# A change to a kernel

A Trainium2 kernel in Tile. Each change is traced through the code before it is run; then its result is given, and at the end why.

## The inputs

From the reference program:

~~~python
D_MODEL = 1024
BATCH = 1
SEQ = 2048
DEPTH = 1
HEAD_DIM = 64
DIFF_WIDTH = D_MODEL // 2
N_DIFF_HEADS = DIFF_WIDTH // (2 * HEAD_DIM)
SB_WIDTH = D_MODEL - DIFF_WIDTH
N_SB_HEADS = SB_WIDTH // HEAD_DIM
MIX_WIDTH = DIFF_WIDTH + SB_WIDTH
D_FF = 4 * D_MODEL
Q_BLOCK = 128
EPS = 1e-6
LAMBDA_STD = 0.1
kernel_name = "hymba_diffattn_stickbreaking_sqrelu"
_first_inputs = setup_inputs
_narrow_inputs = setup_inputs
_drawn_inputs = setup_inputs
def setup_inputs(seed: int = 0) -> dict:
    key = jax.random.key(seed)
    ks = jax.random.split(key, 14)
    f32 = jnp.float32
    n = jax.random.normal
    return {
        "x": n(ks[0], (BATCH, SEQ, D_MODEL), f32),
        "attn_norm": 1.0 + 0.02 * n(ks[1], (DEPTH, D_MODEL), f32),
        "w_in": n(ks[2], (DEPTH, D_MODEL, 3 * MIX_WIDTH), f32) * D_MODEL ** -0.5,
        "lambda_q1": LAMBDA_STD * n(ks[3], (DEPTH, HEAD_DIM), f32),
        "lambda_k1": LAMBDA_STD * n(ks[4], (DEPTH, HEAD_DIM), f32),
        "lambda_q2": LAMBDA_STD * n(ks[5], (DEPTH, HEAD_DIM), f32),
        "lambda_k2": LAMBDA_STD * n(ks[6], (DEPTH, HEAD_DIM), f32),
        "diff_subln": 1.0 + 0.02 * n(ks[7], (DEPTH, 2 * HEAD_DIM), f32),
        "sb_subln": 1.0 + 0.02 * n(ks[8], (DEPTH, HEAD_DIM), f32),
        "w_out": n(ks[9], (DEPTH, MIX_WIDTH, D_MODEL), f32) * MIX_WIDTH ** -0.5,
        "mlp_norm": 1.0 + 0.02 * n(ks[10], (DEPTH, D_MODEL), f32),
        "w_up": n(ks[11], (DEPTH, D_MODEL, D_FF), f32) * D_MODEL ** -0.5,
        "w_down": n(ks[12], (DEPTH, D_FF, D_MODEL), f32) * D_FF ** -0.5,
        "final_norm": 1.0 + 0.02 * n(ks[13], (D_MODEL,), f32),
    }
def setup_inputs(seed=0):
    import zlib
    import numpy as np
    out = dict(_first_inputs(seed))
    spreads = {}
    factors = {'lambda_q1': 4.452,
     'lambda_k1': 3.228,
     'lambda_q2': 8.0,
     'diff_subln': 5.945,
     'sb_subln': 5.279,
     'mlp_norm': 3.765,
     'final_norm': 2.734}
    for name, (base, spread) in spreads.items():
        noise = np.random.default_rng([zlib.crc32(name.encode()), seed]).standard_normal(out[name].shape)
        drawn = base * np.exp(spread * noise) if base else spread * noise
        out[name] = __import__('jax').numpy.asarray(drawn.astype(out[name].dtype))
    for name, factor in factors.items():
        out[name] = (out[name] * factor).astype(out[name].dtype)
    return out
def setup_inputs(seed=0):
    out = dict(_narrow_inputs(seed))
    wider = {'lambda_q2': 12.0, 'diff_subln': 4.01, 'sb_subln': 4.01, 'final_norm': 3.07}
    for name, times in wider.items():
        mean = out[name].mean()
        out[name] = (mean + times * (out[name] - mean)).astype(out[name].dtype)
    return out
def setup_inputs(seed=0):
    import zlib
    import numpy as np
    out = dict(_drawn_inputs(seed))
    spreads = {}
    factors = {'lambda_q2': 8.0}
    for name, (base, spread) in spreads.items():
        noise = np.random.default_rng([zlib.crc32(name.encode()), seed]).standard_normal(out[name].shape)
        drawn = base * np.exp(spread * noise) if base else spread * noise
        out[name] = __import__('jax').numpy.asarray(drawn.astype(out[name].dtype))
    for name, factor in factors.items():
        out[name] = (out[name] * factor).astype(out[name].dtype)
    return out
~~~

## The kernel

This version passes the check below.

~~~python
import math
from contextlib import ExitStack
import concourse.bass as bass
import concourse.tile as tile
from concourse import mybir
from concourse._compat import with_exitstack
F32 = mybir.dt.float32
F32R = mybir.dt.float32r
BF16 = mybir.dt.bfloat16
ACTF = mybir.ActivationFunctionType
ALU = mybir.AluOpType
AX = mybir.AxisListType
PSUM = bass.MemoryType.PSUM
DRAM = bass.MemoryType.DRAM
P = 128
S = 2048
D = 1024
DFF = 4096
HD = 64
NB = 4
BW = 512
NQ = BW // P
KD = D // P
EPS = 1e-6
LAM_INIT = 0.8 - 0.6 * math.exp(-0.3 * 0)
NDIFF = 4
NSB = 8
@with_exitstack
def layer_kernel(ctx: ExitStack, tc: tile.TileContext, a: dict, out: bass.AP):
    nc = tc.nc
    vec, act, pool, pe, sp = nc.vector, nc.scalar, nc.gpsimd, nc.tensor, nc.sync
    const = ctx.enter_context(tc.tile_pool(name="const", bufs=1))
    dram = ctx.enter_context(tc.tile_pool(name="scratch", bufs=1, space=DRAM))
    psp = ctx.enter_context(tc.tile_pool(name="psp", bufs=2, space=PSUM))
    xp = ctx.enter_context(tc.tile_pool(name="xp", bufs=1))
    wp = ctx.enter_context(tc.tile_pool(name="wp", bufs=1))
    tiny = ctx.enter_context(tc.tile_pool(name="tiny", bufs=4))
    def dma(out, in_):
        f = [x.bitcast(F32) if x.dtype == F32R else x for x in (out, in_)]
        sp.dma_start(out=f[0], in_=f[1])
    def ps(tag, bufs=2):
        return psp.tile([P, BW], F32, tag=tag, name=tag, bufs=bufs)
    tmp_ctx = ExitStack()
    tmp_ = tmp_ctx.enter_context(tc.tile_pool(name="setup", bufs=1))
    ident = const.tile([P, P], F32, name="ident")
    dma(ident, a["ident"])
    maskf = tmp_.tile([P, P], F32, name="maskf")
    dma(maskf, a["mask"])
    offs = const.tile([P, NDIFF, NB], F32, name="offs")
    dma(offs, a["offs"])
    g_diff0 = const.tile([P, 1], F32, name="g_diff0")
    dma(g_diff0, a["diff_subln"].rearrange("o p -> p o"))
    g_sb = const.tile([P, 1], F32, name="g_sb")
    for i in range(2):
        dma(g_sb[i * HD:(i + 1) * HD], a["sb_subln"].rearrange("o p -> p o"))
    lqk = tmp_.tile([P, 4, HD], F32, name="lqk")
    for i, n in enumerate(("lambda_q1", "lambda_k1", "lambda_q2", "lambda_k2")):
        dma(lqk[:, i], a[n].to_broadcast([P, HD]))
    rows0 = tmp_.tile([2 * (NDIFF + 1), BW], F32, name="rows0")
    dma(rows0, a["rows"].rearrange("h r q -> (h r) q"))
    identb = const.tile([P, P], BF16, name="identb")
    vec.tensor_copy(out=identb, in_=ident)
    mask = const.tile([P, P], BF16, name="mask")
    vec.tensor_copy(out=mask, in_=maskf)
    ones2 = const.tile([P, 2], F32, name="ones2")
    pool.memset(ones2, 1.0)
    oneh = const.tile([P, 2], F32, name="oneh")
    pool.memset(oneh, 0.0)
    pool.memset(oneh[0:HD, 0:1], 1.0)
    pool.memset(oneh[HD:P, 1:2], 1.0)
    mhalf = const.tile([P, 1], F32, name="mhalf")
    pool.memset(mhalf, -0.5)
    g_diff = const.tile([P, 1], F32, name="g_diff")
    vec.tensor_scalar(out=g_diff, in0=g_diff0, scalar1=1.0 - LAM_INIT, scalar2=None, op0=ALU.mult)
    lprod = tmp_.tile([P, 2, HD], F32, name="lprod")
    lsum = const.tile([P, 2], F32, name="lsum")
    vec.tensor_tensor(out=lprod, in0=lqk[:, 0::2], in1=lqk[:, 1::2], op=ALU.mult)
    vec.tensor_reduce(out=lsum, in_=lprod, axis=AX.X, op=ALU.add)
    lexp = const.tile([P, 2], F32, name="lexp")
    act.activation(out=lexp, in_=lsum, func=ACTF.Exp)
    neglam = const.tile([P, 1], F32, name="neglam")
    vec.tensor_tensor(out=neglam, in0=lexp[:, 1:2], in1=lexp[:, 0:1], op=ALU.subtract)
    vec.tensor_scalar(out=neglam, in0=neglam, scalar1=-LAM_INIT, scalar2=None, op0=ALU.add)
    rowsr = tmp_.tile([2 * (NDIFF + 1), BW], F32R, name="rowsr")
    vec.tensor_copy(out=rowsr, in_=rows0)
    d_rows = dram.tile([NDIFF + 1, 2, BW], F32R, name="d_rows")
    dma(d_rows.rearrange("h r q -> (h r) q"), rowsr)
    tmp_ctx.close()
    def dt(name, shape, dtype=F32R):
        return dram.tile(shape, dtype, name=name)
    d_qk = {}
    for nm, nh in (("dq", 8), ("dk", 8), ("sq", 8), ("sk", 8)):
        for h in range(nh):
            for b in range(NB):
                d_qk[nm, h, b] = dt(f"d_{nm}{h}_{b}", [P, BW])
    d_dv = [dt(f"d_dv{b}", [NQ, P, NDIFF * 2 * P]) for b in range(NB)]
    d_sv = [dt(f"d_sv{b}", [NQ, P, NSB * 2 * HD]) for b in range(NB)]
    d_mx = {(b, g, i): dt(f"d_mx{b}_{g}_{i}", [P, BW]) for b in range(NB) for g in range(KD) for i in range(2)}
    d_h = {(b, i): dt(f"d_h{b}_{i}", [P, D], F32) for b in range(NB) for i in range(NQ)}
    def hi_pool(out, in_):
        pool.tensor_scalar(out=out, in0=in_, scalar1=1.0, scalar2=0.0, op0=ALU.mult, op1=ALU.add)
    def split_w(src, hi_eng, lo_eng):
        raw = wp.tile([P, D], F32, tag="wr", name="wr", bufs=2)
        dma(raw, src)
        wh = wp.tile([P, D], F32R, tag="wh", name="wh", bufs=4)
        wl = wp.tile([P, D], F32R, tag="wl", name="wl", bufs=4)
        if hi_eng == "act":
            act.activation(out=wh, in_=raw, func=ACTF.Copy)
        elif hi_eng == "vec":
            vec.tensor_copy(out=wh, in_=raw)
        else:
            hi_pool(wh, raw)
        eng = vec if lo_eng == "vec" else pool
        eng.tensor_tensor(out=wl, in0=raw, in1=wh.bitcast(F32), op=ALU.subtract)
        return wh, wl
    def rstd_of(ss, n, width, st):
        v = tiny.tile([P, 8], F32, tag=f"rv{st}", name="rv")
        vec.tensor_scalar(out=v[:, :width], in0=ss, scalar1=1.0 / n, scalar2=EPS, op0=ALU.mult, op1=ALU.add)
        r = tiny.tile([P, 8], F32, tag=f"rr{st}", name="rr")
        pool.tensor_tensor(out=r[:, :width], in0=v[:, :width], in1=mhalf.to_broadcast([P, width]), op=ALU.pow)
        return r
    def gain_row(pl, name):
        g = pl.tile([P, D], F32, name=f"g_{name}")
        src = a[name] if len(a[name].shape) == 2 else a[name].rearrange("(o d) -> o d", o=1)
        dma(g, src.to_broadcast([P, D]))
        return g
    def tmp4k(dtype=F32):
        return xp.tile([P, D], dtype, tag="tmp", name="tmp", bufs=2)
    def norm_T(load, gain, th, tl):
        for i in range(NQ):
            x = load(i)
            y = tmp4k()
            ss = tiny.tile([P, 1], F32, tag="ss", name="ss")
            act.activation(out=y, in_=x, func=ACTF.Square, accum_out=ss)
            r = rstd_of(ss, D, 1, "x")
            vec.scalar_tensor_tensor(out=y, in0=x, scalar=r[:, 0:1], in1=gain, op0=ALU.mult, op1=ALU.mult)
            for kh in range(KD // 4):
                t = ps("d")
                for k in range(4):
                    pe.transpose(out=t[:, k * P:(k + 1) * P], in_=y[:, (4 * kh + k) * P:(4 * kh + k + 1) * P],
                                 identity=ident)
                tt = t.rearrange("p (k s) -> p k s", k=4)
                hi = th[:, 4 * kh:4 * kh + 4, i * P:(i + 1) * P]
                act.activation(out=hi, in_=tt, func=ACTF.Copy)
                vec.tensor_tensor(out=tl[:, 4 * kh:4 * kh + 4, i * P:(i + 1) * P], in0=tt, in1=hi.bitcast(F32),
                                  op=ALU.subtract)
    def x_halves():
        return (qp.tile([P, KD, BW], F32R, tag="xh", name="xh", bufs=1),
                qp.tile([P, KD, BW], F32R, tag="xl", name="xl", bufs=1))
    def load_x(b):
        def f(i):
            t = xp.tile([P, D], F32, tag="x", name="x", bufs=2)
            dma(t, a["x"][b * BW + i * P:b * BW + (i + 1) * P, :])
            return t
        return f
    def emit_qkv(b):
        xh, xl = x_halves()
        norm_T(load_x(b), g_attn, xh, xl)
        for e in (list(range(4)) + list(range(4, 8)) + [-1] + list(range(12, 16)) + list(range(16, 20)) + [-2]):
            if e < 0:
                emit_v(b, xh, xl, e == -1)
                continue
            wh, wl = split_w(a["w_qk"][e], "pool", "pool")
            d = ps("d")
            n = 0
            for k in range(KD):
                for w, x in ((wh, xh), (wh, xl), (wl, xh)):
                    pe.matmul(out=d, lhsT=w[:, k * P:(k + 1) * P], rhs=x[:, k], start=n == 0, stop=n == 3 * KD - 1)
                    n += 1
            nm = ("dq", "dk", None, "sq", "sk")[e // 4]
            scale = 0.125 if nm in ("dq", "sq") else 1.0
            hi = qp.tile([P, BW], F32R, tag="eh", name="eh", bufs=2)
            lo = qp.tile([P, BW], F32R, tag="el", name="el", bufs=2)
            act.activation(out=hi, in_=d, func=ACTF.Copy, scale=scale)
            vec.scalar_tensor_tensor(out=lo, in0=d, scalar=scale, in1=hi.bitcast(F32),
                                     op0=ALU.mult, op1=ALU.subtract)
            for j in range(2):
                t = d_qk[nm, 2 * (e % 4) + j, b]
                dma(t[0:HD], hi[j * HD:(j + 1) * HD])
                dma(t[HD:P], lo[j * HD:(j + 1) * HD])
    def emit_v(b, xh, xl, diff):
        ws = [split_w(a["w_v"][0 if diff else 1, kk], "pool", "pool") for kk in range(4)]
        for i in range(NQ):
            d = ps("d")
            n = 0
            for k in range(KD):
                wh, wl = ws[k // 2]
                c = slice((k % 2) * BW, (k % 2 + 1) * BW)
                for x, w in ((xh, wh), (xl, wh), (xh, wl)):
                    pe.matmul(out=d, lhsT=x[:, k, i * P:(i + 1) * P], rhs=w[:, c], start=n == 0, stop=n == 3 * KD - 1)
                    n += 1
            nh, w = (NDIFF, P) if diff else (NSB, HD)
            v = tmp4k(F32R)
            vv = v.rearrange("p (h t e) -> p h t e", h=nh, t=2)
            dd = d.rearrange("p (h e) -> p h e", h=nh)
            act.activation(out=vv[:, :, 0], in_=dd, func=ACTF.Copy)
            vec.tensor_tensor(out=vv[:, :, 1], in0=dd, in1=vv[:, :, 0].bitcast(F32), op=ALU.subtract)
            dma((d_dv if diff else d_sv)[b][i], v)
    E_BUFS = 18
    def etile():
        return ap_.tile([P, BW], F32, tag="e", name="e", bufs=E_BUFS)
    def fin():
        return ap_.tile([P, BW], F32, tag="fin", name="fin", bufs=4)
    def halves_of(t, w):
        hT = ap_.tile([P, BW], F32R, tag="hT", name="hT", bufs=3)
        lT = ap_.tile([P, BW], F32R, tag="lT", name="lT", bufs=3)
        act.activation(out=hT[:, :w], in_=t[:, :w], func=ACTF.Copy)
        vec.tensor_tensor(out=lT[:, :w], in0=t[:, :w], in1=hT[:, :w].bitcast(F32), op=ALU.subtract)
        return hT, lT
    def head_norm(o, sq, onesel, nh, n, gain, b, grp):
        st = ps("pt")
        for i in range(NQ):
            pe.matmul(out=st[:, 2 * i:2 * i + 2], lhsT=sq[:, i * P:(i + 1) * P], rhs=onesel, start=True, stop=True)
        r = rstd_of(st[:, 0:2 * NQ], n, 2 * NQ, "h")
        rb = fin().rearrange("p (i h e) -> p i h e", i=NQ, h=2)
        vec.tensor_copy(out=rb, in_=r.rearrange("p (i h o) -> p i h o", h=2, o=1).to_broadcast([P, NQ, 2, HD]))
        rt = ps("pt")
        for i in range(NQ):
            pe.transpose(out=rt[:, i * P:(i + 1) * P], in_=rb[:, i].rearrange("p h e -> p (h e)"), identity=ident)
        vec.scalar_tensor_tensor(out=o, in0=o, scalar=gain, in1=rt, op0=ALU.mult, op1=ALU.mult)
        hi = ap_.tile([P, BW], F32R, tag="mh", name="mh", bufs=1)
        lo = ap_.tile([P, BW], F32R, tag="ml", name="ml", bufs=1)
        hi_pool(hi, o)
        pool.tensor_tensor(out=lo, in0=o, in1=hi.bitcast(F32), op=ALU.subtract)
        dma(d_mx[b, grp, 0], hi)
        dma(d_mx[b, grp, 1], lo)
    def emit_diff(h, b):
        nch = NB - b
        qa, qb = [], []
        for m in range(2):
            src = d_qk["dq", 2 * h + m, b]
            t = ap_.tile([P, BW], F32R, tag=f"qa{m}", name=f"qa{m}", bufs=2)
            dma(t[0:HD], src[0:HD])
            dma(t[HD:P], src[0:HD])
            qa.append(t)
            t = ap_.tile([P, BW], F32R, tag=f"qb{m}", name=f"qb{m}", bufs=2)
            dma(t[0:HD], src[HD:P])
            dma(t[HD:HD + 2], d_rows[h])
            qb.append(t)
        def load_k(c):
            ks = []
            for m in range(2):
                src = d_qk["dk", 2 * h + m, c]
                ka = ap_.tile([P, BW], F32R, tag=f"ka{m}", name=f"ka{m}", bufs=2)
                dma(ka, src)
                kb = ap_.tile([P, BW], F32R, tag=f"kb{m}", name=f"kb{m}", bufs=2)
                dma(kb[0:HD], src[0:HD])
                dma(kb[HD:HD + 2], d_rows[NDIFF])
                ks.append((ka, kb))
            return ks
        def load_v(c):
            t = ap_.tile([P, NQ, 2 * P], F32R, tag="v", name="vd", bufs=2)
            dma(t, d_dv[c][:, :, h * 2 * P:(h + 1) * 2 * P].rearrange("i p e -> p i e"))
            return t
        o = ps("o", 1)
        for g in range(NQ // 2):
            negm = tiny.tile([P, 2, 2, NB], F32, tag="negm", name="negm", bufs=2)
            l = tiny.tile([P, 2, 2, NB], F32, tag="l", name="l", bufs=2)
            e = {}
            for cc in range(nch):
                ks = load_k(b + cc)
                for i2 in range(2):
                    i = 2 * g + i2
                    c0 = i * P if cc == 0 else 0
                    for m in range(2):
                        s = ps("s", 3)
                        qs = slice(i * P, (i + 1) * P)
                        ka, kb = ks[m]
                        pe.matmul(out=s[:, c0:], lhsT=qb[m][0:HD + 2, qs], rhs=kb[0:HD + 2, c0:], start=True, stop=False)
                        pe.matmul(out=s[:, c0:], lhsT=qa[m][:, qs], rhs=ka[:, c0:], start=False, stop=cc > 0)
                        if cc == 0:
                            pe.matmul(out=s[:, c0:c0 + P], lhsT=identb, rhs=mask, start=False, stop=True)
                        nm = negm[:, i2, m, cc:cc + 1]
                        vec.tensor_reduce(out=nm, in_=s[:, c0:], axis=AX.X, op=ALU.max, negate=True)
                        t = etile()
                        act.activation(out=t[:, c0:], in_=s[:, c0:], func=ACTF.Exp, bias=nm,
                                       accum_out=l[:, i2, m, cc:cc + 1])
                        e[cc, i2, m] = t
            gam = tiny.tile([P, 2, 2, NB], F32, tag="gam", name="gam", bufs=2)
            rl = tiny.tile([P, 2, 2, 1], F32, tag="rl", name="rl", bufs=2)
            if nch > 1:
                nm = negm[:, :, :, 0:nch].rearrange("p i m c -> p (i m) c")
                ll = l[:, :, :, 0:nch].rearrange("p i m c -> p (i m) c")
                gg = gam[:, :, :, 0:nch].rearrange("p i m c -> p (i m) c")
                rr = rl.rearrange("p i m c -> p (i m) c")
                mm = tiny.tile([P, 4, 1], F32, tag="mm", name="mm", bufs=2)
                vec.tensor_tensor(out=nm, in0=nm, in1=offs[:, h:h + 1, 0:nch].to_broadcast([P, 4, nch]), op=ALU.add)
                vec.tensor_reduce(out=mm[:, :, 0], in_=nm, axis=AX.X, op=ALU.min)
                vec.tensor_tensor(out=nm, in0=nm, in1=mm.to_broadcast([P, 4, nch]), op=ALU.subtract)
                act.activation(out=gg, in_=nm, func=ACTF.Exp, scale=-1.0)
                vec.tensor_tensor(out=ll, in0=ll, in1=gg, op=ALU.mult)
                vec.tensor_reduce(out=rr[:, :, 0], in_=ll, axis=AX.X, op=ALU.add)
                vec.reciprocal(out=rl, in_=rl)
                vec.tensor_scalar(out=rl[:, :, 1], in0=rl[:, :, 1], scalar1=neglam, scalar2=None, op0=ALU.mult)
                vec.tensor_tensor(out=gg, in0=gg, in1=rr.to_broadcast([P, 4, nch]), op=ALU.mult)
            else:
                vec.reciprocal(out=gam[:, :, :, 0], in_=l[:, :, :, 0])
                vec.tensor_scalar(out=gam[:, :, 1, 0], in0=gam[:, :, 1, 0], scalar1=neglam, scalar2=None, op0=ALU.mult)
            first = True
            for cc in range(nch):
                vt = load_v(b + cc)
                for i2 in range(2):
                    c0 = (2 * g + i2) * P if cc == 0 else 0
                    p1, p2 = e[cc, i2, 0], e[cc, i2, 1]
                    pool.tensor_scalar(out=p2[:, c0:], in0=p2[:, c0:], scalar1=gam[:, i2, 1, cc:cc + 1], scalar2=0.0,
                                       op0=ALU.mult, op1=ALU.add)
                    vec.scalar_tensor_tensor(out=p1[:, c0:], in0=p1[:, c0:], scalar=gam[:, i2, 0, cc:cc + 1],
                                             in1=p2[:, c0:], op0=ALU.mult, op1=ALU.add)
                for kp in (1, 0):
                    see = [(kt, 2 if cc > 0 else min(2, kt - 2 * g + 1)) for kt in (2 * kp + 1, 2 * kp)]
                    see = [(kt, n) for kt, n in see if n > 0]
                    if not see:
                        continue
                    t = ps("pt")
                    w = 0
                    for kt, n in see:
                        for i2 in range(n):
                            pe.transpose(out=t[:, w:w + P], in_=e[cc, i2, 0][:, kt * P:(kt + 1) * P], identity=ident)
                            w += P
                    hT, lT = halves_of(t, w)
                    w = 0
                    for kt, n in see:
                        dst = o[:, g * 2 * P:g * 2 * P + n * P]
                        last = cc == nch - 1 and kp == 0 and kt == see[-1][0] or (cc == 0 and nch == 1 and kt == 2 * g)
                        for j, (vs, pt) in enumerate(((0, hT), (P, hT), (0, lT))):
                            pe.matmul(out=dst, lhsT=vt[:, kt, vs:vs + P], rhs=pt[:, w:w + n * P],
                                      start=first, stop=last and j == 2)
                            first = False
                        w += n * P
        osb = fin()
        act.activation(out=osb, in_=o, func=ACTF.Copy)
        sq = fin()
        act.activation(out=sq, in_=o, func=ACTF.Square)
        head_norm(osb, sq, ones2, 1, P, g_diff, b, h)
    def emit_sb(h, b, osb):
        nch = NB - b
        src = d_qk["sq", h, b]
        qa = ap_.tile([P, BW], F32R, tag=f"qa{h % 2}", name="sqa", bufs=2)
        qb = ap_.tile([P, BW], F32R, tag=f"qb{h % 2}", name="sqb", bufs=2)
        for j in range(2):
            dma(qa[j * HD:(j + 1) * HD], src[0:HD])
            dma(qb[j * HD:(j + 1) * HD], src[HD:P])
        o = ps("o", 1)
        rprev = [None] * NQ
        for cc in range(nch):
            ka = ap_.tile([P, BW], F32R, tag=f"ka{h % 2}", name="ska", bufs=2)
            dma(ka, d_qk["sk", h, b + cc])
            vt = ap_.tile([P, NQ, P], F32R, tag="v", name="vs", bufs=2)
            dma(vt, d_sv[b + cc][:, :, h * P:(h + 1) * P].rearrange("i p e -> p i e"))
            w = []
            for i in range(NQ):
                c0 = i * P if cc == 0 else 0
                qs = slice(i * P, (i + 1) * P)
                s = ps("s", 3)
                pe.matmul(out=s[:, c0:], lhsT=qa[:, qs], rhs=ka[:, c0:], start=True, stop=False)
                pe.matmul(out=s[:, c0:], lhsT=qb[:, qs], rhs=ka[:, c0:], start=False, stop=True)
                t = etile()
                act.activation(out=t[:, c0:], in_=s[:, c0:], func=ACTF.Tanh, scale=0.5)
                pool.tensor_scalar(out=t[:, c0:], in0=t[:, c0:], scalar1=-0.5, scalar2=0.5, op0=ALU.mult, op1=ALU.add)
                if cc == 0:
                    pool.affine_select(out=t[:, c0:c0 + P], in_=t[:, c0:c0 + P], pattern=[[1, P]],
                                       compare_op=ALU.is_gt, fill=1.0, base=0, channel_multiplier=-1)
                r = etile()
                last = rprev[i][:, BW - 1:BW] if cc else 1.0
                vec.tensor_tensor_scan(out=r[:, c0:], data0=t[:, c0:], data1=t[:, c0:], initial=last,
                                       op0=ALU.mult, op1=ALU.bypass)
                eng = pool if i % 2 else vec
                eng.tensor_tensor(out=t[:, c0 + 1:], in0=r[:, c0:BW - 1], in1=r[:, c0 + 1:], op=ALU.subtract)
                if cc:
                    pool.tensor_tensor(out=t[:, 0:1], in0=last, in1=r[:, 0:1], op=ALU.subtract)
                else:
                    pool.tensor_scalar(out=t[:, c0:c0 + 1], in0=r[:, c0:c0 + 1], scalar1=-1.0, scalar2=1.0,
                                       op0=ALU.mult, op1=ALU.add)
                rprev[i] = r
                w.append(t)
            for kt in reversed(range(NQ)):
                n = kt + 1 if cc == 0 else NQ
                t = ps("pt")
                for i in range(n):
                    pe.transpose(out=t[:, i * P:(i + 1) * P], in_=w[i][:, kt * P:(kt + 1) * P], identity=ident)
                hT, lT = halves_of(t, n * P)
                for j, pt in enumerate((hT, lT)):
                    pe.matmul(out=o[:, :n * P], lhsT=vt[:, kt], rhs=pt[:, :n * P],
                              start=cc == 0 and kt == NQ - 1 and j == 0, stop=cc == nch - 1 and kt == 0 and j == 1)
        lo = fin()
        act.activation(out=lo[0:HD], in_=o[HD:P], func=ACTF.Copy)
        r0 = (h % 2) * HD
        vec.tensor_tensor(out=osb[r0:r0 + HD], in0=o[0:HD], in1=lo[0:HD], op=ALU.add)
    def emit_attention(b):
        for h in range(NDIFF):
            emit_diff(h, b)
        for hp in range(NSB // 2):
            osb = fin()
            emit_sb(2 * hp, b, osb)
            emit_sb(2 * hp + 1, b, osb)
            sq = fin()
            act.activation(out=sq, in_=osb, func=ACTF.Square)
            head_norm(osb, sq, oneh, 2, HD, g_sb, b, NDIFF + hp)
    def emit_out(b):
        xh, xl = x_halves()
        for k in range(KD):
            dma(xh[:, k], d_mx[b, k, 0])
            dma(xl[:, k], d_mx[b, k, 1])
        for dh in range(2):
            ws = [split_w(a["w_out"][dh, kk], "pool", "pool") for kk in range(4)]
            for i in range(NQ):
                d = ps("d")
                n = 0
                for k in range(KD):
                    wh, wl = ws[k // 2]
                    c = slice((k % 2) * BW, (k % 2 + 1) * BW)
                    for x, w in ((xh, wh), (xl, wh), (xh, wl)):
                        pe.matmul(out=d, lhsT=x[:, k, i * P:(i + 1) * P], rhs=w[:, c],
                                  start=n == 0, stop=n == 3 * KD - 1)
                        n += 1
                x = tmp4k()[:, :BW]
                r0 = b * BW + i * P
                dma(x, a["x"][r0:r0 + P, dh * BW:(dh + 1) * BW])
                vec.tensor_tensor(out=x, in0=x, in1=d, op=ALU.add)
                dma(d_h[b, i][:, dh * BW:(dh + 1) * BW], x)
    with tc.tile_pool(name="qkv", bufs=1) as qp, tc.tile_pool(name="attn", bufs=2) as ap_:
        g_attn = gain_row(ap_, "attn_norm")
        for b in (3, 2, 1, 0):
            emit_qkv(b)
            emit_attention(b)
        for b in (3, 2, 1, 0):
            emit_out(b)
    G = 2
    def emit_mlp(bs):
        nb = len(bs)
        xs, accs = [], []
        for b in bs:
            acc = []
            def load(i):
                t = mp.tile([P, D], F32, tag="acc", name="acc", bufs=8)
                dma(t, d_h[b, i])
                acc.append(t)
                return t
            th = mp.tile([P, KD, BW], F32R, tag="mxh", name="mxh", bufs=2)
            tl = mp.tile([P, KD, BW], F32R, tag="mxl", name="mxl", bufs=2)
            norm_T(load, g_mlp, th, tl)
            xs.append((th, tl))
            accs.append(acc)
        for f0 in range(0, DFF // P, G):
            us, wd = {}, {}
            for f in range(f0, f0 + G):
                wh, wl = split_w(a["w_up"][f], "act", "pool")
                for j in range(nb):
                    th, tl = xs[j]
                    z = ps("d")
                    n = 0
                    for k in range(KD):
                        for w, x in ((wh, th), (wh, tl), (wl, th)):
                            pe.matmul(out=z, lhsT=w[:, k * P:(k + 1) * P], rhs=x[:, k], start=n == 0, stop=n == 3 * KD - 1)
                            n += 1
                    r = mp.tile([P, BW], F32, tag="r", name="ur", bufs=2)
                    act.activation(out=r, in_=z, func=ACTF.Relu)
                    u = mp.tile([P, BW], F32, tag="u", name="u", bufs=2)
                    vec.tensor_tensor(out=u, in0=r, in1=z, op=ALU.mult)
                    uh = mp.tile([P, BW], F32R, tag="uh", name="uh", bufs=nb * G + 2)
                    ul = mp.tile([P, BW], F32R, tag="ul", name="ul", bufs=nb * G + 2)
                    act.activation(out=uh, in_=u, func=ACTF.Copy)
                    vec.tensor_tensor(out=ul, in0=u, in1=uh.bitcast(F32), op=ALU.subtract)
                    us[f, j] = uh, ul
                wd[f] = split_w(a["w_down"][f], "act", "pool")
            for j in range(nb):
                for i in range(NQ):
                    for dh in range(2):
                        y = ps("s", 3) if (i * 2 + dh) % 2 else ps("pt")
                        n = 0
                        for f in range(f0, f0 + G):
                            uh, ul = us[f, j]
                            wh, wl = wd[f]
                            c = slice(dh * BW, (dh + 1) * BW)
                            for u, w in ((uh, wh), (ul, wh), (uh, wl)):
                                pe.matmul(out=y, lhsT=u[:, i * P:(i + 1) * P], rhs=w[:, c],
                                          start=n == 0, stop=n == 3 * G - 1)
                                n += 1
                        t = accs[j][i][:, dh * BW:(dh + 1) * BW]
                        vec.tensor_tensor(out=t, in0=t, in1=y, op=ALU.add)
        for j, b in enumerate(bs):
            for i in range(NQ):
                t = accs[j][i]
                y = tmp4k()
                ss = tiny.tile([P, 1], F32, tag="ss", name="ss")
                act.activation(out=y, in_=t, func=ACTF.Square, accum_out=ss)
                r = rstd_of(ss, D, 1, "x")
                vec.scalar_tensor_tensor(out=y, in0=t, scalar=r[:, 0:1], in1=g_fin, op0=ALU.mult, op1=ALU.mult)
                r0 = b * BW + i * P
                dma(out[r0:r0 + P, :], y)
    with tc.tile_pool(name="mlp", bufs=2) as mp:
        g_mlp = gain_row(mp, "mlp_norm")
        g_fin = gain_row(mp, "final_norm")
        emit_mlp((3, 2))
        emit_mlp((1, 0))
def kernel(**inputs):
    import numpy as np
    import concourse.bacc as bacc
    from concourse.bass_utils import run_bass_kernel_spmd
    def c(v):
        return np.ascontiguousarray(v)
    g = {k: np.asarray(v) for k, v in inputs.items()}
    w_in = g["w_in"][0]
    f32 = np.float32
    q = np.arange(BW, dtype=f32)
    rows = np.zeros((NDIFF + 1, 2, BW), f32)
    offs = np.zeros((P, NDIFF, NB), f32)
    for h in range(NDIFF):
        slope = 2.0 ** (-8.0 * (h + 1) / NDIFF)
        rows[h, 0] = slope * q
        rows[h, 1] = -slope
        offs[:, h] = slope * BW * np.arange(NB)
    rows[NDIFF, 0] = 1.0
    rows[NDIFF, 1] = q
    arrays = {
        "x": c(g["x"][0, ::-1]),
        "w_qk": c(w_in.reshape(KD, P, 24, P).transpose(2, 1, 0, 3).reshape(24, P, D)),
        "w_v": c(np.stack([w_in[:, 1024:1536], w_in[:, 2560:3072]]).reshape(2, 4, 2, P, BW)
                 .transpose(0, 1, 3, 2, 4).reshape(2, 4, P, D)),
        "w_out": c(g["w_out"][0].reshape(4, 2, P, 2, BW).transpose(3, 0, 2, 1, 4).reshape(2, 4, P, D)),
        "w_up": c(g["w_up"][0].reshape(KD, P, DFF // P, P).transpose(2, 1, 0, 3).reshape(DFF // P, P, D)),
        "w_down": c(g["w_down"][0].reshape(DFF // P, P, D)),
        "ident": np.eye(P, dtype=f32),
        "mask": np.where(np.arange(P)[None, :] < np.arange(P)[:, None], f32(-1e30), f32(0)).astype(f32),
        "offs": offs,
        "rows": rows,
    }
    for n in ("attn_norm", "lambda_q1", "lambda_k1", "lambda_q2", "lambda_k2", "diff_subln", "sb_subln",
              "mlp_norm", "final_norm"):
        arrays[n] = c(g[n])
    nc = bacc.Bacc("TRN2", target_bir_lowering=False, num_devices=1)
    aps = {k: nc.dram_tensor(k, v.shape, mybir.dt.from_np(v.dtype), kind="ExternalInput").ap()
           for k, v in arrays.items()}
    out = nc.dram_tensor("out", (S, D), F32, kind="ExternalOutput").ap()
    with tile.TileContext(nc) as tc:
        layer_kernel(tc, aps, out)
    r = run_bass_kernel_spmd(nc, [arrays], core_ids=[0])
    return c(np.asarray(r.results[0]["out"])[::-1]).reshape(1, S, D)
~~~

## The check

Each version is built for the chip and then run in the instruction-level simulator with its race detector on. The run must end, and the outputs must be finite and agree with the reference within bounds. A version can fail by a data race, a semaphore race, a deadlock, NaN or inf, wrong values, a read of memory that it has not written, or a refusal by the build. The simulator fills memory that was never written with NaN and refuses most reads of bytes that still belong to an earlier tile. Tile gives a tile its slot at its first write; tiles of one tag take their slots in the order in which the code first writes them, while other ready work may be reordered; a deadlock over slots is found when the kernel is built.

## Change 1, to the kernel above

~~~diff
--- before.py
+++ after.py
@@ -99,20 +99,32 @@
     d_h = {(b, i): dt(f"d_h{b}_{i}", [P, D], F32) for b in range(NB) for i in range(NQ)}
     def hi_pool(out, in_):
         pool.tensor_scalar(out=out, in0=in_, scalar1=1.0, scalar2=0.0, op0=ALU.mult, op1=ALU.add)
-    def split_w(src, hi_eng, lo_eng):
-        raw = wp.tile([P, D], F32, tag="wr", name="wr", bufs=2)
+    def split_w(src, hi_eng="pool", lo_eng="pool"):
+        raw = xp.tile([P, D], F32, tag="x", name="wr", bufs=3)
         dma(raw, src)
         wh = wp.tile([P, D], F32R, tag="wh", name="wh", bufs=4)
         wl = wp.tile([P, D], F32R, tag="wl", name="wl", bufs=4)
         if hi_eng == "act":
             act.activation(out=wh, in_=raw, func=ACTF.Copy)
-        elif hi_eng == "vec":
-            vec.tensor_copy(out=wh, in_=raw)
         else:
             hi_pool(wh, raw)
         eng = vec if lo_eng == "vec" else pool
         eng.tensor_tensor(out=wl, in0=raw, in1=wh.bitcast(F32), op=ALU.subtract)
         return wh, wl
+    kept = {}
+    def keep_w(key, src, hi_eng="pool", lo_eng="pool", keep=True):
+        if key in kept:
+            wh = wp.tile([P, D], F32R, tag="wh", name="wh", bufs=4)
+            wl = wp.tile([P, D], F32R, tag="wl", name="wl", bufs=4)
+            dma(wh, kept[key][0])
+            dma(wl, kept[key][1])
+            return wh, wl
+        w = split_w(src, hi_eng, lo_eng)
+        if keep:
+            kept[key] = [dt(f"d_w{len(kept)}_{i}", [P, D]) for i in range(2)]
+            for i in range(2):
+                dma(kept[key][i], w[i])
+        return w
     def rstd_of(ss, n, width, st):
         v = tiny.tile([P, 8], F32, tag=f"rv{st}", name="rv")
         vec.tensor_scalar(out=v[:, :width], in0=ss, scalar1=1.0 / n, scalar2=EPS, op0=ALU.mult, op1=ALU.add)
@@ -149,7 +161,7 @@
                 qp.tile([P, KD, BW], F32R, tag="xl", name="xl", bufs=1))
     def load_x(b):
         def f(i):
-            t = xp.tile([P, D], F32, tag="x", name="x", bufs=2)
+            t = xp.tile([P, D], F32, tag="x", name="x", bufs=3)
             dma(t, a["x"][b * BW + i * P:b * BW + (i + 1) * P, :])
             return t
         return f
@@ -160,7 +172,7 @@
             if e < 0:
                 emit_v(b, xh, xl, e == -1)
                 continue
-            wh, wl = split_w(a["w_qk"][e], "pool", "pool")
+            wh, wl = keep_w(("qk", e), a["w_qk"][e], keep=b == 2)
             d = ps("d")
             n = 0
             for k in range(KD):
@@ -169,8 +181,8 @@
                     n += 1
             nm = ("dq", "dk", None, "sq", "sk")[e // 4]
             scale = 0.125 if nm in ("dq", "sq") else 1.0
-            hi = qp.tile([P, BW], F32R, tag="eh", name="eh", bufs=2)
-            lo = qp.tile([P, BW], F32R, tag="el", name="el", bufs=2)
+            hi = qp.tile([P, BW], F32R, tag="eh", name="eh", bufs=1)
+            lo = qp.tile([P, BW], F32R, tag="el", name="el", bufs=1)
             act.activation(out=hi, in_=d, func=ACTF.Copy, scale=scale)
             vec.scalar_tensor_tensor(out=lo, in0=d, scalar=scale, in1=hi.bitcast(F32),
                                      op0=ALU.mult, op1=ALU.subtract)
@@ -179,7 +191,7 @@
                 dma(t[0:HD], hi[j * HD:(j + 1) * HD])
                 dma(t[HD:P], lo[j * HD:(j + 1) * HD])
     def emit_v(b, xh, xl, diff):
-        ws = [split_w(a["w_v"][0 if diff else 1, kk], "pool", "pool") for kk in range(4)]
+        ws = [keep_w(("v", diff, kk), a["w_v"][0 if diff else 1, kk], keep=b == 2) for kk in range(4)]
         for i in range(NQ):
             d = ps("d")
             n = 0
@@ -196,14 +208,11 @@
             act.activation(out=vv[:, :, 0], in_=dd, func=ACTF.Copy)
             vec.tensor_tensor(out=vv[:, :, 1], in0=dd, in1=vv[:, :, 0].bitcast(F32), op=ALU.subtract)
             dma((d_dv if diff else d_sv)[b][i], v)
-    E_BUFS = 18
-    def etile():
-        return ap_.tile([P, BW], F32, tag="e", name="e", bufs=E_BUFS)
-    def fin():
-        return ap_.tile([P, BW], F32, tag="fin", name="fin", bufs=4)
-    def halves_of(t, w):
-        hT = ap_.tile([P, BW], F32R, tag="hT", name="hT", bufs=3)
-        lT = ap_.tile([P, BW], F32R, tag="lT", name="lT", bufs=3)
+    def fin(dtype=F32):
+        return ap_.tile([P, BW], dtype, tag="fin", name="fin", bufs=5)
+    def halves_of(t, w, st):
+        hT = ap_.tile([P, BW], F32R, tag=f"hT{st}", name="hT", bufs=2)
+        lT = ap_.tile([P, BW], F32R, tag=f"lT{st}", name="lT", bufs=2)
         act.activation(out=hT[:, :w], in_=t[:, :w], func=ACTF.Copy)
         vec.tensor_tensor(out=lT[:, :w], in0=t[:, :w], in1=hT[:, :w].bitcast(F32), op=ALU.subtract)
         return hT, lT
@@ -218,22 +227,23 @@
         for i in range(NQ):
             pe.transpose(out=rt[:, i * P:(i + 1) * P], in_=rb[:, i].rearrange("p h e -> p (h e)"), identity=ident)
         vec.scalar_tensor_tensor(out=o, in0=o, scalar=gain, in1=rt, op0=ALU.mult, op1=ALU.mult)
-        hi = ap_.tile([P, BW], F32R, tag="mh", name="mh", bufs=1)
-        lo = ap_.tile([P, BW], F32R, tag="ml", name="ml", bufs=1)
+        hi, lo = fin(F32R), fin(F32R)
         hi_pool(hi, o)
         pool.tensor_tensor(out=lo, in0=o, in1=hi.bitcast(F32), op=ALU.subtract)
         dma(d_mx[b, grp, 0], hi)
         dma(d_mx[b, grp, 1], lo)
     def emit_diff(h, b):
         nch = NB - b
+        def etile():
+            return ap_.tile([P, BW], F32, tag="e", name="e", bufs=17)
         qa, qb = [], []
         for m in range(2):
             src = d_qk["dq", 2 * h + m, b]
-            t = ap_.tile([P, BW], F32R, tag=f"qa{m}", name=f"qa{m}", bufs=2)
+            t = ap_.tile([P, BW], F32R, tag=f"qa{m}", name=f"qa{m}", bufs=1)
             dma(t[0:HD], src[0:HD])
             dma(t[HD:P], src[0:HD])
             qa.append(t)
-            t = ap_.tile([P, BW], F32R, tag=f"qb{m}", name=f"qb{m}", bufs=2)
+            t = ap_.tile([P, BW], F32R, tag=f"qb{m}", name=f"qb{m}", bufs=1)
             dma(t[0:HD], src[HD:P])
             dma(t[HD:HD + 2], d_rows[h])
             qb.append(t)
@@ -252,7 +262,7 @@
             t = ap_.tile([P, NQ, 2 * P], F32R, tag="v", name="vd", bufs=2)
             dma(t, d_dv[c][:, :, h * 2 * P:(h + 1) * 2 * P].rearrange("i p e -> p i e"))
             return t
-        o = ps("o", 1)
+        o = ps("od", 1)
         for g in range(NQ // 2):
             negm = tiny.tile([P, 2, 2, NB], F32, tag="negm", name="negm", bufs=2)
             l = tiny.tile([P, 2, 2, NB], F32, tag="l", name="l", bufs=2)
@@ -263,7 +273,7 @@
                     i = 2 * g + i2
                     c0 = i * P if cc == 0 else 0
                     for m in range(2):
-                        s = ps("s", 3)
+                        s = ps("s")
                         qs = slice(i * P, (i + 1) * P)
                         ka, kb = ks[m]
                         pe.matmul(out=s[:, c0:], lhsT=qb[m][0:HD + 2, qs], rhs=kb[0:HD + 2, c0:], start=True, stop=False)
@@ -276,6 +286,7 @@
                         act.activation(out=t[:, c0:], in_=s[:, c0:], func=ACTF.Exp, bias=nm,
                                        accum_out=l[:, i2, m, cc:cc + 1])
                         e[cc, i2, m] = t
+                        yield
             gam = tiny.tile([P, 2, 2, NB], F32, tag="gam", name="gam", bufs=2)
             rl = tiny.tile([P, 2, 2, 1], F32, tag="rl", name="rl", bufs=2)
             if nch > 1:
@@ -317,7 +328,8 @@
                         for i2 in range(n):
                             pe.transpose(out=t[:, w:w + P], in_=e[cc, i2, 0][:, kt * P:(kt + 1) * P], identity=ident)
                             w += P
-                    hT, lT = halves_of(t, w)
+                    hT, lT = halves_of(t, w, "d")
+                    yield
                     w = 0
                     for kt, n in see:
                         dst = o[:, g * 2 * P:g * 2 * P + n * P]
@@ -334,24 +346,26 @@
         head_norm(osb, sq, ones2, 1, P, g_diff, b, h)
     def emit_sb(h, b, osb):
         nch = NB - b
+        def etile():
+            return ap_.tile([P, BW], F32, tag="se", name="se", bufs=9)
         src = d_qk["sq", h, b]
-        qa = ap_.tile([P, BW], F32R, tag=f"qa{h % 2}", name="sqa", bufs=2)
-        qb = ap_.tile([P, BW], F32R, tag=f"qb{h % 2}", name="sqb", bufs=2)
+        qa = ap_.tile([P, BW], F32R, tag="sqa", name="sqa", bufs=1)
+        qb = ap_.tile([P, BW], F32R, tag="sqb", name="sqb", bufs=1)
         for j in range(2):
             dma(qa[j * HD:(j + 1) * HD], src[0:HD])
             dma(qb[j * HD:(j + 1) * HD], src[HD:P])
-        o = ps("o", 1)
+        o = ps("os", 1)
         rprev = [None] * NQ
         for cc in range(nch):
-            ka = ap_.tile([P, BW], F32R, tag=f"ka{h % 2}", name="ska", bufs=2)
+            ka = ap_.tile([P, BW], F32R, tag="ska", name="ska", bufs=2)
             dma(ka, d_qk["sk", h, b + cc])
-            vt = ap_.tile([P, NQ, P], F32R, tag="v", name="vs", bufs=2)
+            vt = ap_.tile([P, NQ, P], F32R, tag="sv", name="vs", bufs=2)
             dma(vt, d_sv[b + cc][:, :, h * P:(h + 1) * P].rearrange("i p e -> p i e"))
             w = []
             for i in range(NQ):
                 c0 = i * P if cc == 0 else 0
                 qs = slice(i * P, (i + 1) * P)
-                s = ps("s", 3)
+                s = ps("s")
                 pe.matmul(out=s[:, c0:], lhsT=qa[:, qs], rhs=ka[:, c0:], start=True, stop=False)
                 pe.matmul(out=s[:, c0:], lhsT=qb[:, qs], rhs=ka[:, c0:], start=False, stop=True)
                 t = etile()
@@ -373,12 +387,14 @@
                                        op0=ALU.mult, op1=ALU.add)
                 rprev[i] = r
                 w.append(t)
+                yield
             for kt in reversed(range(NQ)):
                 n = kt + 1 if cc == 0 else NQ
                 t = ps("pt")
                 for i in range(n):
                     pe.transpose(out=t[:, i * P:(i + 1) * P], in_=w[i][:, kt * P:(kt + 1) * P], identity=ident)
-                hT, lT = halves_of(t, n * P)
+                hT, lT = halves_of(t, n * P, "s")
+                yield
                 for j, pt in enumerate((hT, lT)):
                     pe.matmul(out=o[:, :n * P], lhsT=vt[:, kt], rhs=pt[:, :n * P],
                               start=cc == 0 and kt == NQ - 1 and j == 0, stop=cc == nch - 1 and kt == 0 and j == 1)
@@ -387,22 +403,31 @@
         r0 = (h % 2) * HD
         vec.tensor_tensor(out=osb[r0:r0 + HD], in0=o[0:HD], in1=lo[0:HD], op=ALU.add)
     def emit_attention(b):
-        for h in range(NDIFF):
-            emit_diff(h, b)
-        for hp in range(NSB // 2):
-            osb = fin()
-            emit_sb(2 * hp, b, osb)
-            emit_sb(2 * hp + 1, b, osb)
-            sq = fin()
-            act.activation(out=sq, in_=osb, func=ACTF.Square)
-            head_norm(osb, sq, oneh, 2, HD, g_sb, b, NDIFF + hp)
+        def diff():
+            for h in range(NDIFF):
+                yield from emit_diff(h, b)
+        def sticks():
+            for hp in range(NSB // 2):
+                osb = ap_.tile([P, BW], F32, tag="osb", name="osb", bufs=1)
+                yield from emit_sb(2 * hp, b, osb)
+                yield from emit_sb(2 * hp + 1, b, osb)
+                sq = fin()
+                act.activation(out=sq, in_=osb, func=ACTF.Square)
+                head_norm(osb, sq, oneh, 2, HD, g_sb, b, NDIFF + hp)
+        n = NB - b
+        todo = [[diff(), 0, NDIFF * (2 * 8 * n + 2 * 2 * n)], [sticks(), 0, NSB * (4 * n + 4 * n)]]
+        while todo:
+            s_ = min(todo, key=lambda t: t[1] / t[2])
+            s_[1] += 1
+            if next(s_[0], 0) is not None:
+                todo.remove(s_)
     def emit_out(b):
         xh, xl = x_halves()
         for k in range(KD):
             dma(xh[:, k], d_mx[b, k, 0])
             dma(xl[:, k], d_mx[b, k, 1])
         for dh in range(2):
-            ws = [split_w(a["w_out"][dh, kk], "pool", "pool") for kk in range(4)]
+            ws = [keep_w(("out", dh, kk), a["w_out"][dh, kk]) for kk in range(4)]
             for i in range(NQ):
                 d = ps("d")
                 n = 0
@@ -432,14 +457,17 @@
         for b in bs:
             acc = []
             def load(i):
-                t = mp.tile([P, D], F32, tag="acc", name="acc", bufs=8)
+                t = xp.tile([P, D], F32, tag="x", name="x", bufs=3)
                 dma(t, d_h[b, i])
-                acc.append(t)
                 return t
             th = mp.tile([P, KD, BW], F32R, tag="mxh", name="mxh", bufs=2)
             tl = mp.tile([P, KD, BW], F32R, tag="mxl", name="mxl", bufs=2)
             norm_T(load, g_mlp, th, tl)
             xs.append((th, tl))
+            for i in range(NQ):
+                t = mp.tile([P, D], F32, tag="acc", name="acc", bufs=8)
+                dma(t, d_h[b, i])
+                acc.append(t)
             accs.append(acc)
         for f0 in range(0, DFF // P, G):
             us, wd = {}, {}
@@ -466,7 +494,7 @@
             for j in range(nb):
                 for i in range(NQ):
                     for dh in range(2):
-                        y = ps("s", 3) if (i * 2 + dh) % 2 else ps("pt")
+                        y = ps("s") if (i * 2 + dh) % 2 else ps("pt")
                         n = 0
                         for f in range(f0, f0 + G):
                             uh, ul = us[f, j]
~~~

### Trace

1. The hunks, in order.
- `split_w`: the raw tile moves from `wp` tag "wr" (2 slots) to `xp` tag "x" (3 slots); the "vec" branch goes.
- `keep_w` and `kept`: split weights are saved in DRAM tiles `d_w…` and reloaded.
- `load_x`: "x" has 3 slots. The qkv callers use `keep_w` with `keep=b == 2`; "eh" and "el" fall to 1 slot.
- `fin` takes a dtype and has 5 slots; `halves_of` gets tags per stream, 2 slots each; "mh" and "ml" become `fin` tiles.
- `emit_diff` and `emit_sb` become generators with their own "e" (17), "se" (9), "sqa", "sqb", "ska", "sv", "osb" tags, and banks "od" and "os"; "s" has 2.
- `emit_attention` interleaves the two generators.
- `emit_out` uses `keep_w`; the MLP's norm reads through "x" and its accumulators are loaded afterwards.

2. Can `keep_w` read an unwritten DRAM tile? Blocks run 3, 2, 1, 0. At b=3 `kept` has no qk or v key, so `split_w` runs and nothing is saved. At b=2 each key is absent, `split_w` runs, then `dma(kept[key][i], w[i])` saves both halves. At b=1 and b=0 the key is found and both halves are loaded. For w_out `keep` is true, so b=3 saves and the rest load. The keys `("qk", e)`, `("v", diff, kk)` and `("out", dh, kk)` never meet. Names use `len(kept)`, evaluated before the new key is stored, so both halves share a number and the next key gets another. `dt` is defined above. The write precedes each read in program order, and Tile tracks that dependence. `dma` bitcasts both sides to F32, so no cast is asked of the sync queue. This closes.

3. Does the generator driver drop work? A `yield` gives None, so `next(s_[0], 0) is not None` is false and the generator stays. At exhaustion the default 0 is returned and it is removed. The counts only set the balance: for n=1 the diff weight is 4*(16+4)=80, the stick weight 8*8=64. Any mistake there affects pace, not completeness.

4. PSUM banks: d 2, pt 2, s 2, od 1, os 1, together 8. The passing code has d 2, pt 2, s 3, o 1, also 8. The skill page on PSUM gives 8 banks per partition, and each [128, 512] fp32 tile is one bank. The groups in `od` and `os` are in separate banks, so interleaved start flags cannot clear each other's bits there.

5. Could slots lock up? "e": at b=0 one g holds 4*2*2=16 tiles of 17; the next g's second tile needs one release, which comes after the transposes of the first g, and those need pt, hTd, lTd, "v" and od. "se": one chunk takes 8 tiles of 9. At cc=1 the first `t` takes the ninth slot, and `r` takes a slot freed by a chunk-0 `t` after its transposes. The old `r` tiles are released after the scan and subtraction of cc=1 that use them. No tile waits on a later one.

6. "fin": a diff tail takes osb, sq, rb, hi, lo, exactly 5, with no yield among them. A stick step takes `lo`, and its pair's end takes sq, rb, hi, lo, again without a yield. Each release depends only on earlier reads and writes. "osb" with one slot: the next pair's first write waits for `hi_pool(hi, o)` and the subtraction, both already issued. This is a slowdown only.

7. MLP: `load` takes an "x" tile, read by Square and the scaling, then freed. The accumulators come from `d_h[b, i]` again, written by `emit_out`; 8 slots for 8 tiles. The reload reads the same bytes, so the sum is unchanged.

8. Space: many new tags were added, so the bytes per partition during the attention scope are added up. A [128, 512] fp32 tile is 2048, a [128, 1024] one 4096.
- `xp`: tmp 2*4096, x 3*4096 = 20480.
- `wp`: wh and wl, 8*4096 = 32768.
- `qkv`: xh and xl 2*16384, eh and el 2*2048 = 36864.
- `attn`: fin 10240; hTd, lTd, hTs, lTs 16384; e 34816; qa0, qa1, qb0, qb1 8192; ka and kb 16384; v 8192; se 18432; sqa, sqb 4096; ska 4096; sv 4096; osb 2048. That is 126976.
- `g_attn`: `gain_row` passes no bufs and the pool has `bufs=2`, so 8192; counted as one slot it is 4096.

The sum is 225280, or 221184 with one `g_attn` slot, before `const` and `tiny`.

9. Does it fit? The Trainium skill's SBUF page gives 224 KiB active per partition and about 208 KiB usable after the 16 KiB descriptor scratch, which is 212992 bytes. The excess is 12288 bytes, or 8192 on the kinder count, and `const` (ident 512, identb and mask 256 each, offs 64 and small columns) adds more.

10. The same count on the passing code tests the method: xp 16384, wp 40960, qkv 40960, attn e 36864, fin 8192, hT and lT 12288, mh and ml 4096, q tags 16384, k tags 16384, v 8192, g_attn 8192. That is 208896, which leaves about 3,900 below the about 212,800 usable for `const` and `tiny`, together roughly 2.7 KB. It fits under the stated limit. The change adds exactly 16384 (the attention pool grows by 16384; xp up 4096, wp down 8192, qkv down 4096, fin and the rest included net +24576 in attn). The parenthesis needs correcting: attn goes from 110592 to 135168, +24576, and xp, wp and qkv together give -8192, so the net is +16384.

11. Can pools overlap and save this? `qp` and `ap_` are opened in one `with`, and `xp`, `wp`, `const`, `tiny` through the outer context, so all live together. The setup pool is already closed and is not counted. `call Bacc("TRN2", …)` is unchanged, so no printed line gives the scratch back. Against the whole 224 KiB, 229376 bytes, the total of about 228000 would just fit; the forecast therefore rests on the scratch being reserved.

12. Weighing: dataflow, banks, slots and the DRAM saves close. The one fault is the attention scope's allocation, at least 8 KiB above the usable SBUF on every schedule, met when the build places the pools. The forecast is a refusal by the build for lack of space; the remaining doubt is whether the 16 KiB scratch is withheld here.

Verdict before the run: the build refuses it (chance of passing: 22 in 100).

### Result

The version was refused by the build.

~~~text
ValueError: Not enough space for pool "attn" with 132 kb per partition, max_allocated=0 in MemoryType.SB. There was 117.375 kb per partition left
  Pool allocated at kernel.py:446
  line 564, in kernel: layer_kernel(tc, aps, out)
~~~

## Trying a fix

Step 8 found this fault: its 135168 bytes are the message's 132 kb for pool "attn", g_attn's doubled slot included. Against 117.375 kb left, 14.625 kb are missing. Slots beyond what liveness needs can supply them, leaving both generators and the saved weights.

~~~diff
--- before.py
+++ after.py
@@ -101,5 +101,5 @@
         pool.tensor_scalar(out=out, in0=in_, scalar1=1.0, scalar2=0.0, op0=ALU.mult, op1=ALU.add)
     def split_w(src, hi_eng="pool", lo_eng="pool"):
-        raw = xp.tile([P, D], F32, tag="x", name="wr", bufs=3)
+        raw = xp.tile([P, D], F32, tag="x", name="wr", bufs=2)
         dma(raw, src)
         wh = wp.tile([P, D], F32R, tag="wh", name="wh", bufs=4)
@@ -133,5 +133,5 @@
         return r
     def gain_row(pl, name):
-        g = pl.tile([P, D], F32, name=f"g_{name}")
+        g = pl.tile([P, D], F32, name=f"g_{name}", bufs=1)
         src = a[name] if len(a[name].shape) == 2 else a[name].rearrange("(o d) -> o d", o=1)
         dma(g, src.to_broadcast([P, D]))
@@ -162,5 +162,5 @@
     def load_x(b):
         def f(i):
-            t = xp.tile([P, D], F32, tag="x", name="x", bufs=3)
+            t = xp.tile([P, D], F32, tag="x", name="x", bufs=2)
             dma(t, a["x"][b * BW + i * P:b * BW + (i + 1) * P, :])
             return t
@@ -210,5 +210,5 @@
             dma((d_dv if diff else d_sv)[b][i], v)
     def fin(dtype=F32):
-        return ap_.tile([P, BW], dtype, tag="fin", name="fin", bufs=5)
+        return ap_.tile([P, BW], dtype, tag="fin", name="fin", bufs=3)
     def halves_of(t, w, st):
         hT = ap_.tile([P, BW], F32R, tag=f"hT{st}", name="hT", bufs=2)
@@ -236,5 +236,5 @@
         nch = NB - b
         def etile():
-            return ap_.tile([P, BW], F32, tag="e", name="e", bufs=17)
+            return ap_.tile([P, BW], F32, tag="e", name="e", bufs=16)
         qa, qb = [], []
         for m in range(2):
@@ -360,5 +360,5 @@
             ka = ap_.tile([P, BW], F32R, tag="ska", name="ska", bufs=2)
             dma(ka, d_qk["sk", h, b + cc])
-            vt = ap_.tile([P, NQ, P], F32R, tag="sv", name="vs", bufs=2)
+            vt = ap_.tile([P, NQ, P], F32R, tag="sv", name="vs", bufs=1)
             dma(vt, d_sv[b + cc][:, :, h * P:(h + 1) * P].rearrange("i p e -> p i e"))
             w = []
@@ -458,5 +458,5 @@
             acc = []
             def load(i):
-                t = xp.tile([P, D], F32, tag="x", name="x", bufs=3)
+                t = xp.tile([P, D], F32, tag="x", name="x", bufs=2)
                 dma(t, d_h[b, i])
                 return t
~~~

"attn" falls by 12 kb to 120: g_attn 4, "fin" 4, "e" 2, "sv" 2. One "x" slot fewer raises the space left to 121.375 kb. Sixteen "e" tiles cover a whole g at b=0; "fin" has at most three live; "sv" is read out before its next load; "se" stays at its minimum of 9. The "mlp" pool also fits. A fault hidden behind the refusal remains the risk. Chance of passing: 88 in 100.

The patched version passed the check.

The run confirms that the pools fit and the outputs agree; the patched version was not run on a chip. The patch cures the fault for the check and keeps both generators and the saved weights. It gives up the third "x" slot that the change added, one "e" slot, two "fin" slots and loading the next "sv" tile while one is in use. The edit in `gain_row` also frees slots of `g_mlp` and `g_fin`. No run tested a single reduction alone.

## Why change 1 failed

Every pool open at once must fit, at slots times tile bytes per tag, into what SBUF leaves. The rule comes from the message, with the 208 KiB usable from the SBUF page of the Trainium skill. Before the change the two streams shared tags, so "attn" needed 108 kb where, by the same count, 109.375 kb were free. That margin of 1.375 kb is all that protected these lines.

On a chip. The build refuses this version, so no program exists and nothing reaches a chip.

The trace in hindsight. The forecast was right, by the right cause. Step 8 decided it, with `g_attn` counted in two slots. Step 9's excess of 12288 bytes leaves out `const` and `tiny`; by the message 14976 bytes are missing, and the trace said they add more.

Step 10's "the attention pool grows by 16384" is false: it grows by 24576, as that step then corrects; 16384 is the net growth of all pools. Step 5 places the first release of an "e" tile after the transposes; the tiles `e[cc, i2, 1]` are last read by the `vec.scalar_tensor_tensor` before them, so slots come free sooner, and its conclusion stays.

Step 6's five "fin" tiles are right as the number that a diff tail takes. Fewer are live together, since `sq` and `rb` are read out before the end, and the patched version passed with 3 slots. Steps 11 and 12 left open whether the 16 KiB scratch is withheld; the space left in the message agrees with 208 KiB usable, and not with 224. The patched version's pass shows no second fault behind the refusal.

To carry over. When a change splits shared tags into separate ones so that two streams can run interleaved, add up slots times tile bytes for every pool open at once, including tiles that inherit the pool's default `bufs`, and compare with the roughly 208 KiB per partition.
